# A change to a kernel

A Trainium2 kernel in Tile. Each change is traced through the code before it is run; then its result is given, and at the end why.

## The inputs

From the reference program:

~~~python
D_MODEL = 1024
BATCH = 1
SEQ = 512
DEPTH = 1
DEC_BATCH = 8
DEC_SEQ = 8
PAST_LEN = 4096
PAGE_SIZE = 128
N_MEM = 256
CONV_WIDTH = 3
D_CONV = D_MODEL
RWKV_HEAD = 64
RWKV_HEADS = D_MODEL // RWKV_HEAD
D_RWKV = RWKV_HEADS * RWKV_HEAD
DECAY_LORA = 64
ICL_LORA = 64
MEM_HEADS = 4
MEM_HEAD_DIM = D_MODEL // MEM_HEADS
D_MEM = MEM_HEADS * MEM_HEAD_DIM
N_BRANCH = 3
D_SHIFT = 3 * D_RWKV + DECAY_LORA + ICL_LORA
D_IN = 4 * D_CONV + D_SHIFT + D_RWKV + 2 * D_MEM + N_BRANCH * D_MODEL
NORM_EPS = 1e-6
GN_EPS = RWKV_HEAD * 1e-5
kernel_name = 'hybrid_shortconv_rwkv7_memxattn_step'
_first_inputs = setup_inputs
_narrow_inputs = setup_inputs
~~~

The reference program's inputs, by name, type and shape:

~~~text
x_prompt: float32 [1, 512, 1024]
x_sample: float32 [8, 8, 1024]
mem_prompt: float32 [1, 256, 1024]
cache_mem_k: float32 [1, 8, 256, 4, 256]
cache_mem_v: float32 [1, 8, 256, 4, 256]
state_conv: float32 [1, 8, 2, 1024]
state_shift: float32 [1, 8, 3200]
state_wkv: float32 [1, 8, 16, 64, 64]
norm_in: float32 [1, 1024]
w_in: float32 [1, 1024, 13440]
conv_w: float32 [1, 3, 1024]
conv_b: float32 [1, 1024]
shift_mu: float32 [1, 3200]
decay_w0: float32 [1, 1024]
decay_up: float32 [1, 64, 1024]
icl_a0: float32 [1, 1024]
icl_up: float32 [1, 64, 1024]
k_k: float32 [1, 1024]
k_a: float32 [1, 1024]
r_k: float32 [1, 16, 64]
ln_x_g: float32 [1, 1024]
ln_x_b: float32 [1, 1024]
norm_mem: float32 [1, 1024]
w_mem_kv: float32 [1, 1024, 2048]
w_branch: float32 [1, 3, 1024, 1024]
w_out: float32 [1, 1024, 1024]
norm_final: float32 [1024]
~~~

## The kernel

This version passes the check below. Parts that the changes do not touch are left out, as marked.

~~~python
from contextlib import ExitStack
import numpy as np
import concourse.bass as bass
import concourse.tile as tile
from concourse import mybir
from concourse._compat import with_exitstack
F32 = mybir.dt.float32
F32R = mybir.dt.float32r
AF = mybir.ActivationFunctionType
ALU = mybir.AluOpType
# ... lines 11 to 16 stand in the diff
PCOL = {}
_n = 0
for _name, _w in (("norm_in", 8), ("cw0", 8), ("cw1", 8), ("cw2", 8), ("conv_b", 8), ("mu", 25),
# ... lines 20 to 24 left out
CCOL = {}
# ... lines 26 to 30 left out
NCONST = _n
WH, WB, WC, WG, WP, WGR, WQ, WGM, WM = 0, 8, 16, 24, 32, 57, 65, 73, (81, 89, 97)
def v3(t):
    return t.rearrange("p (h t) -> p h t", h=2)
def pr(t):
    return v3(t)[:, :, 0:256]
def sm(t):
    return v3(t)[:, :, 256:288]
def cs(c):
    return slice(c * 64, c * 64 + 64)
def c9(t):
    return t.rearrange("p (c t) -> p c t", t=64)
def f2(t, c):
# ... lines 44 to 50 stand in the diff
    V, S, G, TE, DMA = nc.vector, nc.scalar, nc.gpsimd, nc.tensor, nc.sync
    def tt(e, out, a, b, op):
        e.tensor_tensor(out=out, in0=a, in1=b, op=op)
    def stt(out, a, s, b, op0, op1):
# ... lines 55 to 60 stand in the diff
    drp = ctx.enter_context(tc.tile_pool(name="drp", bufs=2, space=DRAM))
    pm = ctx.enter_context(tc.tile_pool(name="pm", bufs=2, space=PSUM))
    psd = ctx.enter_context(tc.tile_pool(name="psd", bufs=2, space=PSUM))
# ... lines 64 to 71 stand in the diff
    def pc(n, j):
        a = PCOL[n][0] + j
        return par[:, a:a + 1]
# ... lines 75 to 77 left out
    ident = cc("ident")
    lora_w = cst.tile([128, 1024], F32, name="lora_w")
    shp = cst.tile([128, 25, 8], F32, name="shp")
    scv = cst.tile([128, 8, 8, 2], F32, name="scv")
    ones = cst.tile([128, 128], F32, name="ones")
    nhalf = cst.tile([128, 16], F32, name="nhalf")
# ... lines 84 to 95 left out
    V.tensor_scalar(kah[:, 8:16], pcs("k_a"), -0.5, 1.0, op0=ALU.mult, op1=ALU.add)
    cvo = cst.tile([128, 8, 18], F32, name="cvo")
# ... lines 98 to 128 stand in the diff
        for k in range(8):
            xn = pool.tile([128, ntok], F32, name="xn", bufs=2)
            stt(xn.rearrange("p (h t) -> p h t", h=nh), tr[:, k, :].rearrange("p (h t) -> p h t", h=nh),
# ... lines 132 to 147 stand in the diff
        h = wp.tile([128, 1024], F32R, name="wh", bufs=2)
        l = wp.tile([128, 1024], F32R, name="wl", bufs=2)
        act(h, w)
        tt(G, l, w, h.bitcast(F32), ALU.subtract)
        return h, l
    def mm(src, rh=None, rl=None, n=HT, nh=2):
        rh, rl = (xh, xl) if rh is None else (rh, rl)
        h, l = wload(src.rearrange("p k f -> p (k f)"))
        ps = pm.tile([128, 2, 512], F32, name="m")
        for k in range(8):
            f = slice(k * 128, k * 128 + 128)
            for i, (a, b) in enumerate(((h, rh), (h, rl), (l, rh))):
# ... lines 160 to 175 stand in the diff
            mu = pc("mu", idx)
            G.memset(E[:, 0:1], 0.0)
            act(E[:, 1:513].rearrange("p (h t) -> p h t", h=2), ps[:, :, 0:256], scale=mu)
            act(Es[:, :, 0:1], shp[:, idx, :].unsqueeze(2), scale=mu)
            for hf in range(2):
                act(Es[:, 4 * hf:4 * hf + 4, 1:9],
                    ps[:, hf, 256:288].rearrange("p (b t) -> p b t", t=8), scale=mu)
            V.tensor_copy(sho[:, idx, 0:1], ps[:, 1, 255:256])
            V.tensor_copy(sho[:, idx, 1:9].rearrange("p (h b) -> p h b", h=2),
                          ps[:, :, 256:288].rearrange("p h (b t) -> p h b t", t=8)[:, :, :, 7])
            om = omm[:, idx:idx + 1]
            stt(out[:, 0:512].rearrange("p (h t) -> p h t", h=2), ps[:, :, 0:256], om, E[:, 0:512].rearrange("p (h t) -> p h t", h=2),
                ALU.mult, ALU.add)
            for hf in range(2):
                stt(out[:, 512 + 32 * hf:544 + 32 * hf].rearrange("p (b t) -> p b t", t=8),
                    ps[:, hf, 256:288].rearrange("p (b t) -> p b t", t=8), om,
                    Es[:, 4 * hf:4 * hf + 4, 0:8], ALU.mult, ALU.add)
        def conv(j):
            U = cvp.tile([128, 514 + 80], F32, name="U")
# ... lines 195 to 204 stand in the diff
                   ps[:, hf, 256:288].rearrange("p (b t) -> p b t", t=8),
                   v3(c)[:, hf, 256:288].rearrange("p (b t) -> p b t", t=8), ALU.mult)
            G.tensor_copy(cvo[:, j, 0:2], U[:, 512:514])
            G.tensor_copy(cvo[:, j, 2:18].rearrange("p (b t) -> p b t", t=2), Us[:, :, 8:10])
            y = yc[:, j, :]
            w = [pc("cw%d" % i, j) for i in range(3)]
            def up(i):
                return U[:, i:i + 512].rearrange("p (h t) -> p h t", h=2)
            def us(i, hf):
                return Us[:, 4 * hf:4 * hf + 4, i:i + 8]
            def ys(hf):
                return v3(y)[:, hf, 256:288].rearrange("p (b t) -> p b t", t=8)
            cb = pc("conv_b", j)
            act(pr(y), up(0), AF.Identity, scale=w[0], bias=cb)
            for hf in range(2):
                act(ys(hf), us(0, hf), AF.Identity, scale=w[0], bias=cb)
            for i in (1, 2):
# ... lines 222 to 237 stand in the diff
            G.memset(t, 0.0)
            sbd.append(t)
        osb = []
        for i in range(2):
            t = rw.tile([128, 5, 2, 64], F32, name="osb%d" % i, bufs=1)
            G.memset(t[64:128, 4], 0.0)
            osb.append(t)
# ... lines 245 to 261 stand in the diff
            D = el.tile([128, T], F32, name="D")
            E1 = el.tile([128, T], F32, name="E1")
            F = el.tile([128, T], F32, name="F")
            R = el.tile([128, T], F32, name="R")
            for hs, n in PARTS:
# ... lines 267 to 272 stand in the diff
            act(C, B, AF.Exp, scale=-CD / 2)
            act(D, B, AF.Exp, scale=CD / 2)
            act(A, A, AF.Exp, scale=-CD / 2)
            for hs, n in PARTS:
# ... lines 277 to 291 stand in the diff
            tt(G, fra[:, :, 0, :], c9(r), c9(C), ALU.mult)
            tt(G, fra[:, :, 1, :], c9(F), c9(A), ALU.mult)
            tt(V, F, F, D, ALU.mult)
            stt(F, B, 1.0, F, ALU.add, ALU.mult)
            tt(V, fkb[:, :, 1, :], c9(F), c9(R), ALU.mult)
# ... lines 297 to 311 stand in the diff
                for g in range(2):
                    z = stile()
                    for i in range(4):
                        c = 4 * g + i
                        TE.matmul(z[:, i * 128:i * 128 + 128], f2(fkb, c)[rows], f2(fra, c)[rows],
# ... lines 317 to 322 stand in the diff
                rows = slice(64 * h, 64 * h + 64)
                z = stile()
                TE.matmul(z[:, 0:128], fks[rows], fas[rows], start=True, stop=True)
                tt(V, msk[:, h, 8, :], z[:, 0:128], cc("mgs"), ALU.mult)
# ... lines 327 to 329 left out
            for bl in range(2):
                q0 = 64 + 32 * bl
                DMA.dma_start(out=scr[18 * bl:18 * bl + 18].rearrange("u s t -> s u t"),
                              in_=mu_[q0:q0 + 32, :, q0:q0 + 32])
# ... lines 334 to 340 stand in the diff
            for j in range(31):
                nm, nk = j // 3 + 1, 31 - j
                tv = tmp[:, 0:nm * nk].rearrange("p (m k) -> p m k", k=nk)
# ... lines 344 to 349 stand in the diff
            for bl in range(2):
# ... lines 351 to 356 stand in the diff
                z = stile()
                for i in range(4):
                    TE.transpose(z[:, i * 128:i * 128 + 128], f2(fkb, 4 * g + i), ident)
                t = rw.tile([128, 4, 128], F32, name="chk%d" % g, bufs=1)
                act(t, z.rearrange("p (c t) -> p c t", c=4))
                chk += [t[:, i, :] for i in range(4)]
                z = stile()
                for i in range(4):
                    TE.transpose(z[0:64, i * 128:i * 128 + 128], v[:, cs(4 * g + i)], ident)
# ... lines 366 to 371 stand in the diff
            t = rw.tile([128, 2, 128], F32, name="chs", bufs=1)
            act(t[:, 0, :], z[:, 0:128])
# ... lines 374 to 380 stand in the diff
            z = stile()
            for u in range(16):
# ... lines 383 to 389 stand in the diff
                TE.matmul(z[64:96, u * 32:u * 32 + 32], t1[96:128, u, :], msk[96:128, h, c, 96:128],
                          start=True, stop=True)
# ... lines 392 to 406 stand in the diff
                al = fra[:, c, 1, :]
                rho = fra[:, c, 0, :]
                cur = sb[:, c % 2, :]
# ... lines 410 to 412 left out
                if withs:
                    TE.matmul(ps[64:128, 0:128], al, cur, start=True, stop=False)
                for h in range(2):
                    TE.matmul(ps[64:128, h * 64:h * 64 + 64], msk[0:64, h, c, 64:128],
                              vu[c][0:64, h * 64:h * 64 + 64], start=not withs, stop=(not withs or h == 1))
# ... lines 418 to 429 stand in the diff
                                  vu[c][:, h * 64:h * 64 + 64], start=True, stop=True)
                    for h in range(2):
                        rows = slice(64 * h, 64 * h + 64)
# ... lines 433 to 442 left out
                for h in range(2):
                    TE.matmul(po[orow, h * 64:h * 64 + 64], msk[:, h, c, 0:64],
                              vu[c][:, h * 64:h * 64 + 64], start=not withs, stop=(not withs or h == 1))
                od = ob[orow, c // 2].rearrange("p h v -> p (h v)")
                if c < 8:
# ... lines 448 to 454 stand in the diff
            z = stile()
            for h in range(2):
                m = rw.tile([128, 8, 64], F32, name="mb", tag="mb", bufs=1)
                tt(V, m, vu[8][:, h * 64:h * 64 + 64].unsqueeze(1).to_broadcast([128, 8, 64]), sel8, ALU.mult)
                TE.matmul(z[64 * h:64 * h + 64, :], chk[8][:, h * 64:h * 64 + 64],
                          m.rearrange("p b v -> p (b v)"), start=True, stop=True)
            tt(V, S0, z, S0, ALU.add)
# ... lines 462 to 468 stand in the diff
            V.tensor_scalar(st[:, 0, :], st[:, 0, :], 1.0 / 64, None, op0=ALU.mult)
            tt(V, of, of, st[:, 0, :].unsqueeze(2).to_broadcast([128, 10, 64]), ALU.subtract)
            sq = rw.tile([128, 10, 64], F32, name="sq", tag="mb", bufs=1)
            act(sq, of, AF.Square)
            V.tensor_reduce(st[:, 1, :], sq, axis=AX.X, op=ALU.add)
# ... lines 474 to 479 stand in the diff
                TE.transpose(z[:, i * 128:i * 128 + 128], sq2[:, i, :], ident)
            gn = el.tile([128, T], F32, name="A")
            act(pr(gn), z.rearrange("p (h t) -> p h t", h=2), AF.Identity, scale=pc("ln_g", p), bias=pc("ln_b", p))
            z = stile()
# ... lines 484 to 495 stand in the diff
    acc = late.tile([128, 8, T], F32, name="acc")
    def split(y):
        yh = late.tile([128, 8, T], F32R, name="yh", tag="yh")
        yl = late.tile([128, 8, T], F32R, name="yl", tag="yl")
        for k in range(8):
            act(yh[:, k, :], y[:, k, :])
            tt(V, yl[:, k, :], y[:, k, :], yh[:, k, :].bitcast(F32), ALU.subtract)
        return yh, yl
# ... lines 504 to 513 stand in the diff
            stt(v3(th), v3(th), 1.0, m3(ps), ALU.add, ALU.mult)
            if merged is None:
                tt(G, acc[:, j, :], acc[:, j, :], th, ALU.add)
            else:
                mgh, mgl = merged
# ... lines 519 to 558 stand in the diff
        wk = actx.enter_context(tc.tile_pool(name="wk", bufs=2, reuse_waits="tile"))
        cache = late.tile([128, 2, 2048], F32, name="cache", tag="yl")
        def softmax(z):
            mx = wk.tile([128, 2, 2], F32, name="mx")
            zz = z.rearrange("p (i m) -> p i m", i=2)
            V.tensor_reduce(mx[:, 0, :], zz, axis=AX.X, op=ALU.max, negate=True)
            pe = wk.tile([128, 2, 256], F32, name="pe")
            for i in range(2):
                act(pe[:, i, :], zz[:, i, :], AF.Exp, bias=mx[:, 0, i:i + 1], accum_out=mx[:, 1, i:i + 1])
            rc = wk.tile([128, 2], F32, name="rc")
# ... lines 569 to 646 stand in the diff
        h = pool.tile([128, 8, 512], F32R, name="woh%d" % n, tag=th_)
        l = pool.tile([128, 8, 512], F32R, name="wol%d" % n, tag=tl_)
# ... lines 649 to 655 left out
    DMA.dma_start(out=res, in_=x_nat[0:512, :].rearrange("(i p) f -> p i f", p=128))
    re2 = keep.tile([128, 4, 1024], F32, name="re2", tag="s2")
    DMA.dma_start(out=re2[0:64, 0, :], in_=x_nat[512:576, :])
    nfb = re2[:, 3, :]
    DMA.dma_start(out=nfb, in_=nfin.partition_broadcast(128))
# ... lines 661 to 663 left out
        ps = pm.tile([128, 2, 512], F32, name="m")
        for hf in range(2):
# ... lines 666 to 674 left out
        act(ot, y, AF.Square, accum_out=fs_[0:n, 0, i:i + 1])
# ... lines 676 to 678 left out
        DMA.dma_start(out=o_y[i * 128:i * 128 + n, :], in_=ot)
def _consts():
    c = np.zeros((128, NCONST), np.float32)
    def put(n, a):
        lo, hi = CCOL[n]
# ... lines 684 to 710 left out
def kernel(**inputs):
    import concourse.bacc as bacc
    from concourse.bass_utils import run_bass_kernel_spmd
    I = {k: np.asarray(v) for k, v in inputs.items()}
    xt = _tok(I["x_prompt"], I["x_sample"])
    mem = I["mem_prompt"][0]
# ... lines 717 to 720 left out
    kc = I["cache_mem_k"][0].reshape(8, 256, 8, 128).transpose(0, 3, 2, 1)
    vc = I["cache_mem_v"][0].reshape(8, 256, 1024)
    sw = I["state_wkv"][0].reshape(8, 8, 2, 64, 64).transpose(1, 2, 4, 0, 3).reshape(8, 128, 512)
    sc = np.transpose(_feat(I["state_conv"][0], 8), (0, 1, 2, 3))
    ss = _feat(I["state_shift"][0], 25)
    cols = [I["norm_in"][0], I["conv_w"][0, 0], I["conv_w"][0, 1], I["conv_w"][0, 2], I["conv_b"][0],
            I["shift_mu"][0], I["decay_w0"][0], I["icl_a0"][0], I["k_k"][0], I["k_a"][0],
            I["r_k"][0].reshape(-1), I["ln_x_g"][0], I["ln_x_b"][0], I["norm_mem"][0]]
# ... lines 729 to 735 stand in the diff
        "w_o": I["w_out"][0].reshape(8, 128, 1024),
        "kc": kc, "vc": vc, "swkv": sw, "sconv": sc, "sshift": ss, "par": par,
        "lora": np.concatenate([I["decay_up"][0], I["icl_up"][0]], axis=0),
# ... lines 739 to 744 left out
    for n in arrays:
        arrays[n] = np.ascontiguousarray(arrays[n])
        args.append(nc.dram_tensor(n + "_in", arrays[n].shape, mybir.dt.from_np(arrays[n].dtype), kind="ExternalInput").ap())
    for n, s in outs.items():
        args.append(nc.dram_tensor(n, s, F32, kind="ExternalOutput").ap())
# ... lines 750 to 752 left out
    R = {n: np.asarray(r[n]).reshape(s) for n, s in outs.items()}
# ... lines 754 to 762 left out
    shp = sh[:, 0].reshape(1, 1, 3200)
# ... lines 764 to 768 left out
~~~

## The check

Each version is built for the chip and then run in the instruction-level simulator with its race detector on. The run must end, and the outputs must be finite and agree with the reference within bounds. A version can fail by a data race, a semaphore race, a deadlock, NaN or inf, wrong values, a read of memory that it has not written, or a refusal by the build. The simulator fills memory that was never written with NaN and refuses most reads of bytes that still belong to an earlier tile. Tile gives a tile its slot at its first write; tiles of one tag take their slots in the order in which the code first writes them, while other ready work may be reordered; a deadlock over slots is found when the kernel is built.

## Change 1, to the kernel above

~~~diff
--- before.py
+++ after.py
@@ -11,6 +11,7 @@
 AX = mybir.AxisListType
 PSUM = bass.MemoryType.PSUM
 DRAM = bass.MemoryType.DRAM
+MANUAL = {mybir.EngineType.PE}
 T = 576
 HT = 288
 CD = float(np.exp(-0.5))
@@ -44,7 +45,7 @@
     return t[:, c].rearrange("p n t -> p (n t)")
 PARTS = ((slice(0, 512), 512), (slice(512, 576), 64))
 @with_exitstack
-def hybrid_step(ctx, tc, x_nat, x_t, mem_nat, mem_t, w_in, w_br, w_mk, w_mv, w_o, kc, vc, swkv,
+def hybrid_step(ctx, tc, x_nat, x_t, mem_t, w_in, w_br, w_mk, w_mv, w_o, kc, vc, swkv,
                 sconv, sshift, par_d, lora_d, nfin, const_d,
                 o_y, o_mk, o_mv, o_conv, o_shift, o_wp, o_ws):
     nc = tc.nc
@@ -55,6 +56,7 @@
         V.scalar_tensor_tensor(out=out, in0=a, scalar=s, in1=b, op0=op0, op1=op1)
     def act(out, in_, f=AF.Copy, **k):
         S.activation(out, in_, f, **k)
+    ctx.enter_context(tc.manual_schedule(engines=MANUAL))
     cst = ctx.enter_context(tc.tile_pool(name="cst", bufs=1))
     wp = ctx.enter_context(tc.tile_pool(name="wp", bufs=2))
     keep = ctx.enter_context(tc.tile_pool(name="keep", bufs=1))
@@ -64,8 +66,6 @@
     pch = ctx.enter_context(tc.tile_pool(name="pch", bufs=1, space=PSUM))
     con = cst.tile([128, NCONST], F32, name="con")
     par = cst.tile([128, NPAR], F32, name="par")
-    DMA.dma_start(out=par, in_=par_d)
-    DMA.dma_start(out=con, in_=const_d)
     def cc(n):
         a, b = CCOL[n]
         return con[:, a:b]
@@ -98,31 +98,33 @@
     sho = cst.tile([128, 25, 9], F32, name="sho")
     xh = keep.tile([128, 8, T], F32R, name="xh", tag="s1")
     xl = keep.tile([128, 8, T], F32R, name="xl", tag="s2")
-    def norm_t(nat, tr, ntok, gname, hi, lo, pool):
+    def norm_t(tr, ntok, gname, hi, lo, pool):
         nt = (ntok + 127) // 128
-        full = ntok // 128
-        rem = ntok - full * 128
+        sq = pool.tile([128, ntok], F32, name="sq")
+        for k in range(8):
+            t = pool.tile([128, ntok], F32, name="xn", bufs=2)
+            act(sq if k == 0 else t, tr[:, k, :], AF.Square)
+            if k:
+                tt(V, sq, sq, t, ALU.add)
+        z = psd.tile([128, 512], F32, name="s")
         ss = pool.tile([128, nt], F32, name="ss")
-        if rem:
-            V.memset(ss, 1024.0)
         for i in range(nt):
-            n = 128 if i < full else rem
-            jk = pm.tile([128, 1024], F32, name="m")
-            act(jk[:n], nat[:n, i, :], AF.Square, accum_out=ss[:n, i:i + 1])
-        V.tensor_scalar(ss, ss, 1.0 / 1024, 1e-6, op0=ALU.mult, op1=ALU.add)
+            n = min(128, ntok - i * 128)
+            TE.matmul(z[0:n, i:i + 1], sq[:, i * 128:i * 128 + n], ones[:, 0:1], start=True, stop=True)
+            V.tensor_scalar(ss[0:n, i:i + 1], z[0:n, i:i + 1], 1.0 / 1024, 1e-6, op0=ALU.mult, op1=ALU.add)
         rs = pool.tile([128, nt], F32, name="rs")
-        tt(G, rs, ss, nhalf[:, :nt], ALU.pow)
         bc = pm.tile([128, 2, 512], F32, name="m")
         half = HT if ntok == T else ntok
         for i in range(nt):
-            n = 128 if i < full else rem
-            dg = pool.tile([128, 128], F32, name="dg")
-            V.tensor_scalar(dg, ident, rs[:, i:i + 1], None, op0=ALU.mult)
+            n = min(128, ntok - i * 128)
+            tt(G, rs[0:n, i:i + 1], ss[0:n, i:i + 1], nhalf[0:n, 0:1], ALU.pow)
+            dg = pool.tile([128, 128], F32, name="dg", bufs=2)
+            V.tensor_scalar(dg[0:n], ident[0:n], rs[0:n, i:i + 1], None, op0=ALU.mult)
             t0 = i * 128
             while t0 < i * 128 + n:
                 h = t0 // half
                 t1 = min(i * 128 + n, (h + 1) * half)
-                TE.matmul(bc[:, h, t0 - h * half:t1 - h * half], ones[:n], dg[:n, t0 - i * 128:t1 - i * 128],
+                TE.matmul(bc[:, h, t0 - h * half:t1 - h * half], ones[0:n], dg[0:n, t0 - i * 128:t1 - i * 128],
                           start=True, stop=True)
                 t0 = t1
         nh = ntok // half
@@ -132,16 +134,6 @@
                 pc(gname, k), bc[:, 0:nh, 0:half], ALU.mult, ALU.mult)
             act(hi[:, k, :], xn)
             tt(V, lo[:, k, :], xn, hi[:, k, :].bitcast(F32), ALU.subtract)
-    with tc.tile_pool(name="xi", bufs=1) as xi:
-        nat = xi.tile([128, 5, 1024], F32, name="nat")
-        tr = xi.tile([128, 8, T], F32, name="tr")
-        DMA.dma_start(out=nat[:, 0:4, :], in_=x_nat[0:512, :].rearrange("(i p) f -> p i f", p=128))
-        DMA.dma_start(out=nat[0:64, 4, :], in_=x_nat[512:576, :])
-        DMA.dma_start(out=tr, in_=x_t)
-        norm_t(nat, tr, T, "norm_in", xh, xl, xi)
-    DMA.dma_start(out=lora_w, in_=lora_d)
-    DMA.dma_start(out=shp, in_=sshift)
-    DMA.dma_start(out=scv, in_=sconv)
     def wload(src):
         w = wp.tile([128, 1024], F32, name="w", bufs=2)
         DMA.dma_start(out=w, in_=src)
@@ -160,16 +152,80 @@
                 for hf in range(nh):
                     TE.matmul(ps[:, hf, :n], a[:, f], b[:, k, hf * n:hf * n + n],
                               start=(k == 0 and i == 0), stop=(k == 7 and i == 2))
+            yield
         return ps
     def m3(ps):
         return ps[:, :, 0:HT]
+    class Lane:
+        def __init__(self):
+            self.q, self.cur, self.wait = [], None, 0
+        def busy(self):
+            return self.cur is not None or bool(self.q)
+        def step(self):
+            if self.wait > 0:
+                self.wait -= 1
+                return
+            if self.cur is None:
+                if not self.q:
+                    return
+                self.cur = self.q.pop(0)
+            try:
+                self.wait = next(self.cur) or 0
+            except StopIteration:
+                self.cur, self.wait = None, 0
+    chain_lane, prep_lane = Lane(), Lane()
+    lanes = [chain_lane, prep_lane]
+    def drive(main):
+        for _ in main:
+            for ln in lanes:
+                ln.step()
+    with tc.tile_pool(name="xi", bufs=1) as xi:
+        mtr = xi.tile([128, 8, 256], F32, name="mtr")
+        DMA.dma_start(out=mtr[:, 0:4], in_=mem_t[:, 0:4])
+        DMA.dma_start(out=mtr[:, 4:8], in_=mem_t[:, 4:8])
+        DMA.dma_start(out=par, in_=par_d)
+        DMA.dma_start(out=con, in_=const_d)
+        tr = xi.tile([128, 8, T], F32, name="tr")
+        mh = xi.tile([128, 8, 256], F32R, name="mh")
+        ml = xi.tile([128, 8, 256], F32R, name="ml")
+        def kv():
+            norm_t(mtr, 256, "norm_mem", mh, ml, xi)
+            for j in range(8):
+                ps = yield from mm(w_mk[j], mh, ml, 256, 1)
+                st = xi.tile([128, 256], F32, name="kst", bufs=2)
+                act(st, ps[:, 0, 0:256])
+                DMA.dma_start(out=o_mk[j], in_=st)
+                if j == 0:
+                    for k in range(4):
+                        DMA.dma_start(out=tr[:, 2 * k:2 * k + 2], in_=x_t[:, 2 * k:2 * k + 2])
+                if j == 5:
+                    norm_t(tr, T, "norm_in", xh, xl, xi)
+            pv = [pm.tile([128, 2, 512], F32, name="m") for _ in range(2)]
+            for k in range(8):
+                h, l = wload(w_mv[k])
+                for t in range(2):
+                    ts = slice(t * 128, t * 128 + 128)
+                    for n in range(2):
+                        ns = slice(n * 512, n * 512 + 512)
+                        for i, (a, b) in enumerate(((mh, h), (mh, l), (ml, h))):
+                            TE.matmul(pv[t][:, n, :], a[:, k, ts], b[:, ns],
+                                      start=(k == 0 and i == 0), stop=(k == 7 and i == 2))
+                    yield
+            for t in range(2):
+                st = xi.tile([128, 1024], F32, name="vst")
+                act(st.rearrange("p (n f) -> p n f", n=2), pv[t])
+                DMA.dma_start(out=o_mv[t * 128:t * 128 + 128, :], in_=st)
+        drive(kv())
+    DMA.dma_start(out=lora_w, in_=lora_d)
+    DMA.dma_start(out=shp, in_=sshift)
+    DMA.dma_start(out=scv, in_=sconv)
     yc = keep.tile([128, 8, T], F32, name="yc", tag="s3")
     orw = keep.tile([128, 8, T], F32, name="orw", tag="s4")
     with ExitStack() as rctx:
-        shf = rctx.enter_context(tc.tile_pool(name="shf", bufs=2))
-        el = rctx.enter_context(tc.tile_pool(name="el", bufs=1))
-        rw = rctx.enter_context(tc.tile_pool(name="rw", bufs=2))
-        cvp = rctx.enter_context(tc.tile_pool(name="cvp", bufs=1))
+        shf = rctx.enter_context(tc.tile_pool(name="shf", bufs=2, reuse_waits="tile"))
+        el = rctx.enter_context(tc.tile_pool(name="el", bufs=1, reuse_waits="tile"))
+        rw = rctx.enter_context(tc.tile_pool(name="rw", bufs=2, reuse_waits="tile"))
+        cvp = rctx.enter_context(tc.tile_pool(name="cvp", bufs=1, reuse_waits="tile"))
         def shift(ps, idx, out):
             E = shf.tile([128, 513 + 72], F32, name="E")
             Es = E[:, 513:585].rearrange("p (b t) -> p b t", t=9)
@@ -195,10 +251,11 @@
             Us = U[:, 514:594].rearrange("p (b t) -> p b t", t=10)
             G.memset(U[:, 0:2], 0.0)
             G.tensor_copy(Us[:, :, 0:2], scv[:, j])
-            ps = mm(w_in[WC + j])
+            ps = yield from mm(w_in[WC + j])
             c = cvp.tile([128, T], F32, name="c")
             act(v3(c), m3(ps))
-            ps = mm(w_in[WH + j])
+            yield "tile"
+            ps = yield from mm(w_in[WH + j])
             tt(V, U[:, 2:514].rearrange("p (h t) -> p h t", h=2), ps[:, :, 0:256], pr(c), ALU.mult)
             for hf in range(2):
                 tt(V, Us[:, 4 * hf:4 * hf + 4, 2:10],
@@ -222,16 +279,21 @@
                 stt(pr(y), up(i), w[i], pr(y), ALU.mult, ALU.add)
                 for hf in range(2):
                     stt(ys(hf), us(i, hf), w[i], ys(hf), ALU.mult, ALU.add)
-            ps = mm(w_in[WB + j])
+            yield "tile"
+            ps = yield from mm(w_in[WB + j])
             stt(v3(y), m3(ps), 0.5, v3(y), ALU.mult, ALU.mult)
-            ps = mm(w_in[WG + j])
+            yield "tile"
+            ps = yield from mm(w_in[WG + j])
             th = cvp.tile([128, T], F32, name="c")
             act(v3(th), m3(ps), AF.Tanh, scale=0.5)
             stt(v3(th), v3(th), 1.0, m3(ps), ALU.add, ALU.mult)
             tt(G, y, y, th, ALU.mult)
+            yield "tile"
         lor = rw.tile([128, T], F32, name="lor", bufs=1)
-        shift(mm(w_in[WP + 24]), 24, lor)
-        act(lor[0:64], lor[0:64], AF.Tanh)
+        def lora():
+            ps = yield from mm(w_in[WP + 24])
+            shift(ps, 24, lor)
+            act(lor[0:64], lor[0:64], AF.Tanh)
         sbd = []
         for i in range(2):
             t = rw.tile([128, 2, 128], F32, name="sbd%d" % i, bufs=1)
@@ -245,17 +307,17 @@
         sel8 = cc("sel").unsqueeze(2).to_broadcast([128, 8, 64])
         def stile():
             return psd.tile([128, 512], F32, name="s")
-        def pair(p):
+        want = [0]
+        def rkv(p):
+            out = []
+            for i in range(3):
+                ps = yield from mm(w_in[WP + 8 * i + p])
+                t = el.tile([128, T], F32, name="rkv"[i])
+                shift(ps, 8 * i + p, t)
+                out.append(t)
+            prep_lane.q.append(prep(p, *out))
+        def prep(p, r, k, v):
             fs = slice(p * 128, p * 128 + 128)
-            S0 = rw.tile([128, 512], F32, name="S0", bufs=1)
-            DMA.dma_start(out=S0, in_=swkv[p])
-            r = el.tile([128, T], F32, name="r")
-            k = el.tile([128, T], F32, name="k")
-            v = el.tile([128, T], F32, name="v")
-            shift(mm(w_in[WP + p]), p, r)
-            shift(mm(w_in[WP + 8 + p]), 8 + p, k)
-            shift(mm(w_in[WP + 16 + p]), 16 + p, v)
-            yield
             A = el.tile([128, T], F32, name="A")
             B = el.tile([128, T], F32, name="B")
             C = el.tile([128, T], F32, name="C")
@@ -267,6 +329,7 @@
                 z = stile()
                 TE.matmul(z[:, :n], lora_w[0:64, fs], lor[0:64, hs], start=True, stop=True)
                 act(A[:, hs], z[:, :n], AF.Tanh, scale=0.5, bias=w0h[:, p:p + 1])
+            yield 1
             V.tensor_scalar(A, A, 1.0, None, op0=ALU.add)
             V.tensor_tensor_scan(out=B, data0=cc("rst"), data1=A, initial=0.0, op0=ALU.mult, op1=ALU.add)
             tt(G, A, B, A, ALU.subtract)
@@ -277,15 +340,20 @@
                 z = stile()
                 TE.matmul(z[:, :n], lora_w[64:128, fs], lor[64:128, hs], start=True, stop=True)
                 act(B[:, hs], z[:, :n], AF.Tanh, scale=0.5, bias=w0h[:, 8 + p:9 + p])
+            yield 1
             act(E1, B, AF.Identity, scale=kah[:, p:p + 1], bias=kah[:, 8 + p:9 + p])
             act(R, k, AF.Square, scale=pc("k_k", p))
             act(F, k, scale=pc("k_k", p))
             tt(V, E1, E1, k, ALU.mult)
+            yield 2
             for hs, n in PARTS:
                 z = stile()
                 TE.matmul(z[:, :n], cc("blk"), R[:, hs], start=True, stop=True)
                 act(k[:, hs], z[:, :n], AF.Identity, scale=2.0, bias=eps_d)
-            V.reciprocal(R, k)
+            yield 1
+            for i in range(4):
+                V.reciprocal(R[:, 144 * i:144 * i + 144], k[:, 144 * i:144 * i + 144])
+                yield 0
             fkb = rw.tile([128, 9, 2, 64], F32, name="fkb", bufs=1)
             fra = rw.tile([128, 9, 2, 64], F32, name="fra", bufs=2)
             tt(V, fkb[:, :, 0, :], c9(E1), c9(D), ALU.mult)
@@ -297,15 +365,17 @@
             pcl = rw.tile([128, 16], F32, name="pcl")
             G.tensor_copy(pcl[:, 0:8], C[:, 0:512].rearrange("p (c t) -> p c t", t=64)[:, :, 63])
             G.tensor_copy(pcl[:, 8:16], C[:, 512:576].rearrange("p (c t) -> p c t", t=8)[:, :, 7])
+            yield 4
             tt(G, E1, E1, r, ALU.mult)
             rkb = rw.tile([128, 128], F32, name="rkb", bufs=1)
             V.tensor_scalar(rkb, cc("blk"), pc("r_k", p), None, op0=ALU.mult)
+            yield 2
             for (hs, n), od in zip(PARTS, (pr(orw[:, p, :]), sm(orw[:, p, :]))):
                 z = stile()
                 TE.matmul(z[:, :n], rkb, E1[:, hs], start=True, stop=True)
                 tt(V, od, z[:, :n].rearrange("p (h t) -> p h t", h=2),
                    v[:, hs].rearrange("p (h t) -> p h t", h=2), ALU.mult)
-            yield
+            yield 1
             msk = rw.tile([128, 2, 9, 128], F32, name="msk")
             for h in range(2):
                 rows = slice(64 * h, 64 * h + 64)
@@ -317,6 +387,7 @@
                                   start=True, stop=True)
                     tt(V, msk[:, h, 4 * g:4 * g + 4, :], z.rearrange("p (c t) -> p c t", c=4),
                        cc("mgp").unsqueeze(1).to_broadcast([128, 4, 128]), ALU.mult)
+                    yield 0
             fks = f2(fkb, 8)
             fas = f2(fra, 8)
             for h in range(2):
@@ -334,7 +405,8 @@
             nin = rw.tile([108, 32, 32], F32, name="nin", bufs=1)
             for q in range(3):
                 DMA.dma_start(out=nin[36 * q:36 * q + 36], in_=scr)
-            yield
+            want[0] = p + 1
+            yield 6
             Z = rw.tile([108, 11, 32], F32, name="Z", bufs=1)
             tmp = rw.tile([108, 11 * 32], F32, name="tmp", bufs=1)
             G.tensor_copy(Z, cc("init")[0:108].rearrange("p (m k) -> p m k", k=32))
@@ -344,6 +416,8 @@
                 tt(V, tv, Z[:, 0:nm, j:j + 1].to_broadcast([108, nm, nk]),
                    nin[:, j:j + 1, j + 1:32].to_broadcast([108, nm, nk]), ALU.mult)
                 tt(V, Z[:, 0:nm, j + 1:32], Z[:, 0:nm, j + 1:32], tv, ALU.subtract)
+                if j % 2:
+                    yield 0
             sq3 = sco.rearrange("u (m q) k -> q u m k", q=3)
             for q in range(3):
                 DMA.dma_start(out=sq3[q], in_=Z[36 * q:36 * q + 36])
@@ -351,6 +425,7 @@
                 q0 = 64 + 32 * bl
                 DMA.dma_start(out=mu_[q0:q0 + 32, :, q0:q0 + 32],
                               in_=sco[18 * bl:18 * bl + 18, 0:32, :].rearrange("u s t -> s u t"))
+            yield 6
             chk = []
             vu = []
             for g in range(2):
@@ -366,6 +441,7 @@
                 t = rw.tile([128, 4, 128], F32, name="vu%d" % g, bufs=1)
                 act(t[0:64], z[0:64].rearrange("p (c t) -> p c t", c=4))
                 vu += [t[:, i, :] for i in range(4)]
+                yield 1
             z = stile()
             TE.transpose(z[:, 0:128], fks, ident)
             TE.transpose(z[0:64, 128:256], v[:, 512:576], ident)
@@ -374,7 +450,7 @@
             act(t[0:64, 1, :], z[0:64, 128:256])
             chk.append(t[:, 0, :])
             vu.append(t[:, 1, :])
-            yield
+            yield 1
             t1 = rw.tile([128, 16, 32], F32, name="t1", bufs=1)
             for h in range(2):
                 V.transpose(t1[64:96, 8 * h:8 * h + 8, :], msk[64:96, h, 0:8, 64:96])
@@ -383,7 +459,9 @@
                 h, c = u // 8, u % 8
                 TE.matmul(z[96:128, u * 32:u * 32 + 32], msk[64:96, h, c, 96:128], t1[64:96, u, :],
                           start=True, stop=True)
+            yield 0
             act(t1[96:128], z[96:128].rearrange("p (u t) -> p u t", u=16))
+            yield 1
             z = stile()
             for u in range(16):
                 h, c = u // 8, u % 8
@@ -392,15 +470,21 @@
             for h in range(2):
                 V.tensor_copy(msk[64:96, h, 0:8, 96:128],
                               z[64:96, h * 256:h * 256 + 256].rearrange("p (u t) -> p u t", u=8))
-            yield
+            chain_lane.q.append(chain(p, msk, fra, chk, vu, pcl))
+        def chain(p, msk, fra, chk, vu, pcl):
+            fas = f2(fra, 8)
+            S0 = rw.tile([128, 512], F32, name="S0", bufs=1)
+            DMA.dma_start(out=S0, in_=swkv[p])
+            yield 1
             sp = rw.tile([128, 2, 64], F32, name="sp", bufs=1)
-            for h in range(2):
-                rows = slice(64 * h, 64 * h + 64)
-                z = stile()
-                TE.matmul(z, fas[rows], S0[rows], start=True, stop=True)
-                m = rw.tile([128, 8, 64], F32, name="mb", tag="mb", bufs=1)
-                tt(V, m, z.rearrange("p (b v) -> p b v", b=8), sel8, ALU.mult)
-                V.tensor_reduce(sp[:, h, :], m.rearrange("p b v -> p v b"), axis=AX.X, op=ALU.add)
+            def sample_s0():
+                for h in range(2):
+                    rows = slice(64 * h, 64 * h + 64)
+                    z = stile()
+                    TE.matmul(z, fas[rows], S0[rows], start=True, stop=True)
+                    m = rw.tile([128, 8, 64], F32, name="mb", tag="mb", bufs=1)
+                    tt(V, m, z.rearrange("p (b v) -> p b v", b=8), sel8, ALU.mult)
+                    V.tensor_reduce(sp[:, h, :], m.rearrange("p b v -> p v b"), axis=AX.X, op=ALU.add)
             sb = sbd[p % 2]
             ob = osb[p % 2]
             for c in list(range(8)) + [8]:
@@ -418,12 +502,16 @@
                 y = rw.tile([128, 128], F32, name="y")
                 if c < 8:
                     V.tensor_copy(y[64:128], ps[64:128, 0:128])
+                    if c == 2:
+                        sample_s0()
                 else:
                     tt(V, y[64:128], ps[64:128, 0:128], sp[64:128].rearrange("p h v -> p (h v)"), ALU.add)
+                yield 0
                 for h in range(2):
                     TE.matmul(ps[64:128, 128 + h * 64:192 + h * 64], msk[64:128, h, c, 64:128],
                               y[64:128, h * 64:h * 64 + 64], start=True, stop=True)
                 act(vu[c][64:128], ps[64:128, 128:256])
+                yield 0
                 if c < 8:
                     for h in range(2):
                         TE.matmul(ps[64 * h:64 * h + 64, 256:320], chk[c][:, h * 64:h * 64 + 64],
@@ -448,7 +536,7 @@
                     act(od, po[orow, 0:128])
                 else:
                     tt(V, od, po[orow, 0:128], sp[0:64].rearrange("p h v -> p (h v)"), ALU.add)
-                yield
+                yield 0
             for h in range(2):
                 rows = slice(64 * h, 64 * h + 64)
                 DMA.dma_start(out=o_wp[p, rows, :], in_=sb[rows, 0, h * 64:h * 64 + 64])
@@ -462,7 +550,7 @@
             tt(G, S0.rearrange("p (b v) -> p b v", b=8), S0.rearrange("p (b v) -> p b v", b=8),
                pcl[:, 8:16].unsqueeze(2).to_broadcast([128, 8, 64]), ALU.mult)
             DMA.dma_start(out=o_ws[p], in_=S0)
-            yield
+            yield 0
             of = ob.rearrange("p c h v -> p (c h) v")
             st = rw.tile([128, 3, 10], F32, name="st", bufs=1)
             V.tensor_reduce(st[:, 0, :], of, axis=AX.X, op=ALU.add)
@@ -474,6 +562,7 @@
             V.tensor_scalar(st[:, 1, :], st[:, 1, :], 1.0 / 64, 64e-5, op0=ALU.mult, op1=ALU.add)
             tt(G, st[:, 2, :], st[:, 1, :], nhalf[:, 0:10], ALU.pow)
             tt(V, sq, of, st[:, 2, :].unsqueeze(2).to_broadcast([128, 10, 64]), ALU.mult)
+            yield 8
             sq2 = sq.rearrange("p (c h) v -> p c (h v)", h=2)
             z = stile()
             for i in range(4):
@@ -484,12 +573,27 @@
             TE.transpose(z[:, 0:64], sq2[0:64, 4, :], ident[0:64, 0:64])
             act(sm(gn), z[:, 0:64].rearrange("p (h t) -> p h t", h=2), AF.Identity, scale=pc("ln_g", p), bias=pc("ln_b", p))
             tt(G, orw[:, p, :], orw[:, p, :], gn, ALU.add)
-        def run(g):
-            for _ in g:
-                pass
-        for p in range(8):
-            run(pair(p))
-            conv(p)
+        def rwkv_main():
+            yield from lora()
+            p = 0
+            cg = (x for j in range(8) for x in conv(j))
+            more = True
+            while True:
+                if p < 8 and want[0] >= p:
+                    yield from rkv(p)
+                    p += 1
+                elif more:
+                    more = False
+                    for x in cg:
+                        if x == "tile":
+                            more = True
+                            break
+                        yield
+                elif prep_lane.busy() or chain_lane.busy() or p < 8:
+                    yield
+                else:
+                    return
+        drive(rwkv_main())
     DMA.dma_start(out=o_conv, in_=cvo)
     DMA.dma_start(out=o_shift, in_=sho)
     late = ctx.enter_context(tc.tile_pool(name="late", bufs=1, reuse_waits="tile"))
@@ -504,10 +608,10 @@
     def branch(i, y, first=False, merged=None):
         yh, yl = split(y)
         for j in range(8):
-            ps = mm(w_in[WM[i] + j])
+            ps = yield from mm(w_in[WM[i] + j])
             th = late.tile([128, T], F32, name="bth", bufs=2)
             act(v3(th), m3(ps), AF.Tanh, scale=0.5)
-            ps = mm(w_br[8 * i + j], yh, yl)
+            ps = yield from mm(w_br[8 * i + j], yh, yl)
             if first:
                 stt(v3(acc[:, j, :]), v3(th), 1.0, m3(ps), ALU.add, ALU.mult)
                 continue
@@ -519,40 +623,18 @@
                 tt(V, th, acc[:, j, :], th, ALU.add)
                 act(mgh[:, j, :], th, scale=0.5)
                 stt(mgl[:, j, :], th, 0.5, mgh[:, j, :].bitcast(F32), ALU.mult, ALU.subtract)
-    branch(0, yc, first=True)
+    drive(branch(0, yc, first=True))
     kv = late.tile([128, 2, 2048], F32, name="kv", tag="yh")
     kt = kv[:, 0, :].rearrange("p (j m) -> p j m", j=8)
     vt = kv[:, 1, :].rearrange("p (i f) -> p i f", i=2)
-    mx_ = keep.tile([128, 2, 2048], F32, name="memx", tag="s3")
-    mnat = mx_[:, 0, :].rearrange("p (i f) -> p i f", i=2)
-    mtr = mx_[:, 1, :].rearrange("p (k t) -> p k t", k=8)
-    with tc.tile_pool(name="mi", bufs=1) as mi:
-        mh = mi.tile([128, 8, 256], F32R, name="mh")
-        ml = mi.tile([128, 8, 256], F32R, name="ml")
-        DMA.dma_start(out=mnat, in_=mem_nat.rearrange("(i p) f -> p i f", p=128))
-        DMA.dma_start(out=mtr, in_=mem_t)
-        norm_t(mnat, mtr, 256, "norm_mem", mh, ml, mi)
+    DMA.dma_start(out=kt, in_=o_mk.rearrange("j p m -> p j m"))
+    DMA.dma_start(out=vt, in_=o_mv.rearrange("(i p) f -> p i f", p=128))
+    q = keep.tile([128, 8, T], F32, name="q", tag="s3")
+    def queries():
         for j in range(8):
-            ps = mm(w_mk[j], mh, ml, 256, 1)
-            act(kt[:, j, :], ps[:, 0, 0:256])
-            DMA.dma_start(out=o_mk[j], in_=kt[:, j, :])
-        pv = [pm.tile([128, 2, 512], F32, name="m") for _ in range(2)]
-        for k in range(8):
-            h, l = wload(w_mv[k])
-            for t in range(2):
-                ts = slice(t * 128, t * 128 + 128)
-                for n in range(2):
-                    ns = slice(n * 512, n * 512 + 512)
-                    for i, (a, b) in enumerate(((mh, h), (mh, l), (ml, h))):
-                        TE.matmul(pv[t][:, n, :], a[:, k, ts], b[:, ns],
-                                  start=(k == 0 and i == 0), stop=(k == 7 and i == 2))
-        for t in range(2):
-            act(vt[:, t, :].rearrange("p (n f) -> p n f", n=2), pv[t])
-        DMA.dma_start(out=o_mv.rearrange("(i p) f -> p i f", p=128), in_=vt)
-    q = keep.tile([128, 8, T], F32, name="q", tag="s3")
-    for j in range(8):
-        ps = mm(w_in[WQ + j])
-        act(v3(q[:, j, :]), m3(ps), scale=1.0 / 16)
+            ps = yield from mm(w_in[WQ + j])
+            act(v3(q[:, j, :]), m3(ps), scale=1.0 / 16)
+    drive(queries())
     def stile():
         return psd.tile([128, 512], F32, name="s")
     with ExitStack() as actx:
@@ -569,78 +651,97 @@
             V.reciprocal(rc, mx[:, 1, :])
             tt(V, pe, pe, rc.unsqueeze(2).to_broadcast([128, 2, 256]), ALU.mult)
             return pe
-        qb = wk.tile([128, 8, 8, 32], F32, name="qb", bufs=1)
-        G.memset(qb, 0.0)
+        def attend():
+            qb = wk.tile([128, 8, 8, 32], F32, name="qb", bufs=1)
+            G.memset(qb, 0.0)
+            for j in range(8):
+                h = j // 2
+                for s in range(2):
+                    V.tensor_copy(qb[:, j, 4 * s:4 * s + 4, h * 8:h * 8 + 8],
+                                  sm(q[:, j, :])[:, s].rearrange("p (b t) -> p b t", t=8))
+            for h in range(4):
+                ptt = wk.tile([128, 2, 4, 128], F32, name="ptt", bufs=1)
+                for g in range(2):
+                    z = stile()
+                    for i in range(2):
+                        for d in range(2):
+                            o = g * HT + i * 128
+                            TE.matmul(z[:, i * 256:i * 256 + 256], q[:, 2 * h + d, o:o + 128], kt[:, 2 * h + d, :],
+                                      start=(d == 0), stop=(d == 1))
+                    yield 0
+                    pe = softmax(z)
+                    yield 3
+                    z = stile()
+                    for i in range(2):
+                        for mt in range(2):
+                            TE.transpose(z[:, (mt * 2 + i) * 128:(mt * 2 + i) * 128 + 128],
+                                         pe[:, i, mt * 128:mt * 128 + 128], ident)
+                    act(ptt[:, :, 2 * g:2 * g + 2, :], z.rearrange("p (m i t) -> p m i t", m=2, i=2))
+                    yield 0
+                for d in range(2):
+                    z = stile()
+                    for mt in range(2):
+                        f0 = (2 * h + d) * 128
+                        TE.matmul(z, vt[:, mt, f0:f0 + 128], ptt[:, mt].rearrange("p i t -> p (i t)"),
+                                  start=(mt == 0), stop=(mt == 1))
+                    act(pr(q[:, 2 * h + d, :]), z.rearrange("p (h t) -> p h t", h=2))
+                    yield 0
+            zs = stile()
+            for b in range(8):
+                kb = cache[:, b % 2, :].rearrange("p (j m) -> p j m", j=8)
+                DMA.dma_start(out=kb, in_=kc[b])
+                g, r0 = b // 4, (b % 4) * 32
+                for j in range(8):
+                    TE.matmul(zs[r0:r0 + 32, g * 256:g * 256 + 256], qb[:, j, b, :], kb[:, j, :],
+                              start=(j == 0), stop=(j == 7))
+                yield 0
+            pe = softmax(zs)
+            yield 4
+            pst = wk.tile([128, 2, 2, 128], F32, name="pst", bufs=1)
+            z = stile()
+            for g in range(2):
+                for mt in range(2):
+                    TE.transpose(z[:, (mt * 2 + g) * 128:(mt * 2 + g) * 128 + 128],
+                                 pe[:, g, mt * 128:mt * 128 + 128], ident)
+            act(pst, z.rearrange("p (m g t) -> p m g t", m=2, g=2))
+            zo = stile()
+            for b in range(8):
+                vb = cache[:, b % 2, :].rearrange("p (i f) -> p i f", i=2)
+                DMA.dma_start(out=vb, in_=vc[b].rearrange("(i p) f -> p i f", p=128))
+                for j in range(8):
+                    col = (b % 4) * 32 + (j // 2) * 8
+                    for mt in range(2):
+                        TE.matmul(zo[:, j * 64 + b * 8:j * 64 + b * 8 + 8], vb[:, mt, j * 128:j * 128 + 128],
+                                  pst[:, mt, b // 4, col:col + 8], start=(mt == 0), stop=(mt == 1))
+                yield 0
+            for hf in range(2):
+                act(q.rearrange("p j (h t) -> p j h t", h=2)[:, :, hf, 256:288],
+                    zo.rearrange("p (j h t) -> p j h t", j=8, h=2)[:, :, hf, :])
+        sg = wk.tile([128, 8, T], F32, name="sg", bufs=1)
+        def gmem():
+            for j in range(8):
+                ps = yield from mm(w_in[WGM + j])
+                act(v3(sg[:, j, :]), m3(ps), AF.Tanh, scale=0.5)
+                stt(v3(sg[:, j, :]), v3(sg[:, j, :]), 1.0, m3(ps), ALU.add, ALU.mult)
+            while chain_lane.busy():
+                yield
+        chain_lane.q.append(attend())
+        drive(gmem())
         for j in range(8):
-            h = j // 2
-            for s in range(2):
-                V.tensor_copy(qb[:, j, 4 * s:4 * s + 4, h * 8:h * 8 + 8],
-                              sm(q[:, j, :])[:, s].rearrange("p (b t) -> p b t", t=8))
-        for h in range(4):
-            ptt = wk.tile([128, 2, 4, 128], F32, name="ptt", bufs=1)
-            for g in range(2):
-                z = stile()
-                for i in range(2):
-                    for d in range(2):
-                        o = g * HT + i * 128
-                        TE.matmul(z[:, i * 256:i * 256 + 256], q[:, 2 * h + d, o:o + 128], kt[:, 2 * h + d, :],
-                                  start=(d == 0), stop=(d == 1))
-                pe = softmax(z)
-                z = stile()
-                for i in range(2):
-                    for mt in range(2):
-                        TE.transpose(z[:, (mt * 2 + i) * 128:(mt * 2 + i) * 128 + 128],
-                                     pe[:, i, mt * 128:mt * 128 + 128], ident)
-                act(ptt[:, :, 2 * g:2 * g + 2, :], z.rearrange("p (m i t) -> p m i t", m=2, i=2))
-            for d in range(2):
-                z = stile()
-                for mt in range(2):
-                    f0 = (2 * h + d) * 128
-                    TE.matmul(z, vt[:, mt, f0:f0 + 128], ptt[:, mt].rearrange("p i t -> p (i t)"),
-                              start=(mt == 0), stop=(mt == 1))
-                act(pr(q[:, 2 * h + d, :]), z.rearrange("p (h t) -> p h t", h=2))
-        zs = stile()
-        for b in range(8):
-            kb = cache[:, b % 2, :].rearrange("p (j m) -> p j m", j=8)
-            DMA.dma_start(out=kb, in_=kc[b])
-            g, r0 = b // 4, (b % 4) * 32
-            for j in range(8):
-                TE.matmul(zs[r0:r0 + 32, g * 256:g * 256 + 256], qb[:, j, b, :], kb[:, j, :],
-                          start=(j == 0), stop=(j == 7))
-        pe = softmax(zs)
-        pst = wk.tile([128, 2, 2, 128], F32, name="pst", bufs=1)
-        z = stile()
-        for g in range(2):
-            for mt in range(2):
-                TE.transpose(z[:, (mt * 2 + g) * 128:(mt * 2 + g) * 128 + 128],
-                             pe[:, g, mt * 128:mt * 128 + 128], ident)
-        act(pst, z.rearrange("p (m g t) -> p m g t", m=2, g=2))
-        zo = stile()
-        for b in range(8):
-            vb = cache[:, b % 2, :].rearrange("p (i f) -> p i f", i=2)
-            DMA.dma_start(out=vb, in_=vc[b].rearrange("(i p) f -> p i f", p=128))
-            for j in range(8):
-                col = (b % 4) * 32 + (j // 2) * 8
-                for mt in range(2):
-                    TE.matmul(zo[:, j * 64 + b * 8:j * 64 + b * 8 + 8], vb[:, mt, j * 128:j * 128 + 128],
-                              pst[:, mt, b // 4, col:col + 8], start=(mt == 0), stop=(mt == 1))
-        for hf in range(2):
-            act(q.rearrange("p j (h t) -> p j h t", h=2)[:, :, hf, 256:288],
-                zo.rearrange("p (j h t) -> p j h t", j=8, h=2)[:, :, hf, :])
+            stt(q[:, j, :], sg[:, j, :], 0.5, q[:, j, :], ALU.mult, ALU.mult)
     def gate(w, y):
         for j in range(8):
-            ps = mm(w_in[w + j])
+            ps = yield from mm(w_in[w + j])
             th = late.tile([128, T], F32, name="bth", bufs=2)
             act(v3(th), m3(ps), AF.Tanh, scale=0.5)
             stt(v3(th), v3(th), 1.0, m3(ps), ALU.add, ALU.mult)
             stt(y[:, j, :], th, 0.5, y[:, j, :], ALU.mult, ALU.mult)
-    gate(WGM, q)
-    branch(2, q)
-    gate(WGR, orw)
+    drive(branch(2, q))
+    drive(gate(WGR, orw))
     fin = ctx.enter_context(tc.tile_pool(name="fin", bufs=1, reuse_waits="tile"))
     mgh = fin.tile([128, 8, T], F32R, name="mgh")
     mgl = fin.tile([128, 8, T], F32R, name="mgl")
-    branch(1, orw, merged=(mgh, mgl))
+    drive(branch(1, orw, merged=(mgh, mgl)))
     wo = []
     for n in range(2):
         pool, th_, tl_ = ((keep, "s3", "s4"), (late, "yh", "yl"))[n]
@@ -729,7 +830,7 @@
     par = np.concatenate([c.reshape(-1, 128).T for c in cols], axis=1)
     arrays = {
         "x_nat": xt, "x_t": xt.T.reshape(8, 128, T).transpose(1, 0, 2),
-        "mem_nat": mem, "mem_t": mem.T.reshape(8, 128, 256).transpose(1, 0, 2),
+        "mem_t": mem.T.reshape(8, 128, 256).transpose(1, 0, 2),
         "w_in": tiles(I["w_in"][0]),
         "w_br": np.concatenate([tiles(I["w_branch"][0, i]) for i in range(3)], axis=0),
         "w_mk": tiles(wkv[:, :1024]), "w_mv": wkv[:, 1024:].reshape(8, 128, 1024),
~~~

### Trace

1. Hunks in order.
- `MANUAL = {mybir.EngineType.PE}` and `tc.manual_schedule(engines=MANUAL)`: TensorE instructions are issued in code order.
- Signature and `arrays` lose `mem_nat`. The `par`/`con` loads move into the `xi` block.
- `norm_t`: sums of squares now come from `sq`, `ones[:, 0:1]` and a `psd` tile `z`.
- `mm` yields once per k. `Lane`, `drive`, `chain_lane` and `prep_lane` are new.
- `xi` now holds the memory K/V work; `o_mk` and `o_mv` are read back later into `kt` and `vt`.
- The `rctx` pools get `reuse_waits="tile"`. `conv` yields `"tile"`.
- `pair` splits into `rkv`, `prep` and `chain`, with `want` as gate. The first sample-state products move into `sample_s0`, at c=2.
- `branch`, `gate` and `queries` become generators; `attend` runs as a lane beside `gmem`, with a new `sg` of [128,8,576] in `wk`.

2. `norm_t`. For k=0 the code squares into `sq`; for k=1..7 into `t`, then adds. The k=0 `t` is never written, so it takes no slot. For T=576, nt=5, and the last piece has n=64. The matmul writes `z[0:64, 4:5]` from `sq[:, 512:576]`, and ss, pow and dg all use `[0:n]`, so rows 64 to 127 are never read. Each matmul is its own start/stop group, so clearing the bank's bits harms no open sum. VectorE reads column i while TensorE may want column i+1 of that bank; Tile serializes two engines on one bank. GpSimd sees only `rs`, `ss` and `nhalf`, all SBUF. `par` and `con` are loaded before the first `pc(...)` or `ident` read in this function. Early constants such as `kah` read `par` before the DMA in code order. Is that a read of unwritten data? `V.tensor_scalar(kah[:, 8:16], pcs("k_a"), ...)` stands in the text above the new `DMA.dma_start(out=par, in_=par_d)`.

3. Following that question. In the old text the load stood directly after `par = cst.tile(...)`, ahead of the `kah` line. The diff removes it there and puts it inside `with tc.tile_pool(name="xi", ...)`. The context line `V.tensor_scalar(kah[:, 8:16], pcs("k_a"), -0.5, 1.0, ...)` is unchanged at function level, between the `par` allocation and `cvo`. Line 77, where `pcs` is defined, is left out, but its name and the `PCOL` scheme, as in `pc`, make it a slice of `par`. Could the line be inside a function called later? Its indentation is four spaces, that of `cvo = cst.tile(...)` and `lora_w = cst.tile(...)`, so it executes at once. No hunk falls between old lines 67 and 98, so no replacement load exists.

4. What Tile does with it. Dependencies are recorded as instructions are traced. When the `kah` instruction is traced, `par` has had no write. The later DMA is then a write after that read, so at best it is ordered after the read. The scheduler cannot turn it into the producer. A tile gets its slot at its first write, so this read of `par`, before any write, has either no address or never-written bytes. The builder may refuse it or the simulator meets NaN memory; both concern a read of memory never written. `kah` later feeds `act(E1, B, AF.Identity, scale=kah..., bias=kah...)`, so the value matters.

5. The remaining places. Memory K/V: `pv` takes both `pm` slots after the eighth `mm` tile is evacuated. At j=5 `norm_t(tr, ...)` needs one `pm` tile and one `psd` tile, with none held open. `tr` is loaded at j=0 in four pieces covering k=0..7. The name `kv` is a function until after `drive(kv())`, and is rebound later; no clash.

6. Lanes. Let prep start at trip a. Its steps fall at a, a+2, a+4, a+7, a+9..a+13, a+18, a+21, a+23..a+27; `want` is set at s=a+27. The inversion follows at s+7..s+22, the `v` transposes at s+29, s+31 and s+33, the end at s+38. First pair: conv tiles start at a+8m, so rkv(1) starts at a+32=s+5 and writes the new `v` at s+29, ahead in code of the old `v`'s last reads. The `v` tag has one slot, so that shift waits. Must TensorE get past it? The next conv tile occupies trips s+29..s+36 in the other `pm` slot, and the transposes lie inside. For p=1 the start is s+3, for p=2 it is s+1: then a second conv tile starts at s+33, just before the last transpose. It can take the slot the first conv tile frees, since slots come from a free pool; only strict rotation would block it. A residual deadlock risk, not a certain one.

7. Chain p starts at s+39, runs 27 yields from s+41, and writes `gn` (tag `A`) at s+78. prep(p+1) started at s+39 and last reads its `A` at s+52. No crossing. `chk` and `vu` are rewritten at s+95, after the chain has ended. `sq` holds `mb` across `yield 8`, with no other user of that tag outside the chain.

8. `wk` with `sg`: 18432 + qb 8192 + ptt 4096 + pe 4096 + pst 2048 + about 128 = 36992 bytes. `fin` later holds `mgh` and `mgl`, 36864 bytes, at the same stack position in the passing code. Using visible widths, wp 24576, keep 73728, late 59904 and cst about 14100 give about 209300 against about 212,800. It fits on the printed numbers; `NCONST` is not fully printed. `attend` holds at most two `psd` tiles, and `q` is multiplied by `sg` only after `while chain_lane.busy()` ends.

9. Readback of `o_mk`/`o_mv`: the stores are traced before the loads into `kt` and `vt`, so those loads are recorded as reads after these writes, and `kt` also waits on branch 0's use of `yh`, far downstream. Ordered on the printed lines.

10. Weighing. The step 3 finding needs a second look at the removed lines: the removed loads at old lines 67 and 68 are the only early ones, and the `kah` line is printed unchanged at old line 95. Nothing printed writes `par` before it. This is certain on every schedule, unlike the slot question of step 6. The forecast is a read of `par` before its first write.

Verdict before the run: it reads memory that it has not written, or goes out of bounds (chance of passing: 6 in 100).

### Result

The version read memory that it had not written, or went out of bounds.

~~~text
RuntimeError: Attempt to read data for sbuf tensor par_78 (id: 7) accessed memory that's uninitialized
~~~

## Trying a fix

Steps 2 to 4 of the trace found this fault. The message's `par_78` (id 7) is the tile `par`: the function-level line `V.tensor_scalar(kah[:, 8:16], pcs("k_a"), ...)` reads it before the load that the change moved into the `xi` block. The load has to come first.

~~~diff
--- before.py
+++ after.py
@@ -67,4 +67,5 @@
     con = cst.tile([128, NCONST], F32, name="con")
     par = cst.tile([128, NPAR], F32, name="par")
+    DMA.dma_start(out=par, in_=par_d)
     def cc(n):
         a, b = CCOL[n]
@@ -184,5 +185,4 @@
         DMA.dma_start(out=mtr[:, 0:4], in_=mem_t[:, 0:4])
         DMA.dma_start(out=mtr[:, 4:8], in_=mem_t[:, 4:8])
-        DMA.dma_start(out=par, in_=par_d)
         DMA.dma_start(out=con, in_=const_d)
         tr = xi.tile([128, 8, T], F32, name="tr")
~~~

The load again precedes every printed read of `par`, so `kah` depends on it, and no space is added. `con` keeps its new place: its first printed data read is `ident` in `norm_t`, though a left-out constant line could read it earlier. The main risk is a second fault that the first one hid. Chance of passing: 71 in 100.

The patched version passed the check.

The run confirms that the early load of `par` closes the fault and that `con` can stay late; the patched version was not run on a chip. It cures the fault and gives up one part of the change: the `par` load again precedes the two `mtr` loads. Moving the early readers below the late load was another place to mend.

## Why change 1 failed

The deciding rule comes from the code and the message: a read must follow, in traced order, the write that supplies its bytes. The simulator's message names no instruction, so the first reader may also be one of the left-out lines just above `kah`; the same load supplies either.

A chip would be harmed (not run): `kah` would be built from whatever SBUF held, and it is the scale and bias of `act(E1, B, AF.Identity, ...)`. The early load protected the same line in the passing kernel.

The trace in hindsight. Steps 3 and 4 decided it: no load before the `kah` line, and a later DMA cannot be its producer. Step 10 is false in "the `kah` line is printed unchanged at old line 95": the left-out block runs to 95, so that line is 96. The doubts about a slot deadlock in step 6 and the unseen `NCONST` in step 8 are settled for this check, because the patched version keeps both the lanes and the tiles and passed. Step 3 rested on the left-out `pcs`, and its "Line 77, where `pcs` is defined" is unsupported: lines 75 to 77 are all left out, so the line of the definition is not printed.

To carry over. When a load of constants is moved later to let other DMAs go first, list every read of that tile between the old and the new place, the one-off precomputations at function level included. A producer traced after its reader is only ordered behind it.
